# A change to a kernel

A Trainium2 kernel in Tile. Each change is traced through the code before it is run; then its result is given, and at the end why.

## The inputs

From the reference program:

~~~python
D_MODEL = 1024
BATCH = 1
SEQ = 1024
DEPTH = 1
CHUNK = 64
D_POOL = D_MODEL // 2
POOL_WINDOWS = (2, 4, 8, 16)
POOL_GROUPS = len(POOL_WINDOWS)
POOL_GC = D_POOL // POOL_GROUPS
D_MLSTM = D_MODEL // 2
N_HEADS = 4
HEAD_DIM = D_MLSTM // N_HEADS
CONV_K = 4
N_GROUPS = 4
EXPERTS_PER_GROUP = 8
N_EXPERTS = N_GROUPS * EXPERTS_PER_GROUP
TOP_K = 2
D_EXPERT = D_MODEL // 2
MOE_BLOCK = 128
EPS = 1e-6
SPLIT_SIZES = (D_POOL, D_MLSTM, D_MLSTM, D_MLSTM, D_MLSTM, N_HEADS, N_HEADS, D_MODEL, D_MODEL)
N_IN = sum(SPLIT_SIZES)
kernel_name = "hybrid_pool_mlstm_hmoe_block"
_drawn_inputs = setup_inputs
def setup_inputs(seed: int = 0) -> dict:
    key = jax.random.key(seed)
    ks = jax.random.split(key, 24)
    nrm = jax.random.normal
    f32 = jnp.float32
    x = nrm(ks[0], (BATCH, SEQ, D_MODEL), f32)
    g_mix = 1.0 + 0.1 * nrm(ks[1], (DEPTH, D_MODEL), f32)
    w_in = nrm(ks[2], (DEPTH, D_MODEL, N_IN), f32) * D_MODEL ** -0.5
    b_i = 0.1 * nrm(ks[3], (DEPTH, N_HEADS), f32)
    b_f = jnp.linspace(3.0, 6.0, N_HEADS, dtype=f32)[None] + 0.1 * nrm(ks[4], (DEPTH, N_HEADS), f32)
    b_if = jnp.concatenate([b_i, b_f], axis=-1)
    conv_q = nrm(ks[5], (DEPTH, CONV_K, D_MLSTM), f32) * CONV_K ** -0.5
    conv_k = nrm(ks[6], (DEPTH, CONV_K, D_MLSTM), f32) * CONV_K ** -0.5
    g_head = 1.0 + 0.1 * nrm(ks[7], (DEPTH, D_MLSTM), f32)
    w_pool = nrm(ks[8], (DEPTH, POOL_GROUPS, POOL_GC, POOL_GC), f32) * POOL_GC ** -0.5
    pool_scale = 1.0 + 0.1 * nrm(ks[9], (DEPTH, D_POOL), f32)
    w_br_a = nrm(ks[10], (DEPTH, D_POOL, D_MODEL), f32) * D_POOL ** -0.5
    w_br_b = nrm(ks[11], (DEPTH, D_MLSTM, D_MODEL), f32) * D_MLSTM ** -0.5
    w_out = nrm(ks[12], (DEPTH, D_MODEL, D_MODEL), f32) * D_MODEL ** -0.5
    g_ffn = 1.0 + 0.1 * nrm(ks[13], (DEPTH, D_MODEL), f32)
    w_rg = nrm(ks[14], (DEPTH, D_MODEL, N_GROUPS), f32) * D_MODEL ** -0.5
    b_rg = 0.01 * nrm(ks[15], (DEPTH, N_GROUPS), f32)
    w_re = nrm(ks[16], (DEPTH, D_MODEL, N_EXPERTS), f32) * D_MODEL ** -0.5
    b_re = 0.01 * nrm(ks[17], (DEPTH, N_EXPERTS), f32)
    w_e_gate = nrm(ks[18], (DEPTH, N_EXPERTS, D_MODEL, D_EXPERT), f32) * D_MODEL ** -0.5
    w_e_up = nrm(ks[19], (DEPTH, N_EXPERTS, D_MODEL, D_EXPERT), f32) * D_MODEL ** -0.5
    w_e_down = nrm(ks[20], (DEPTH, N_EXPERTS, D_EXPERT, D_MODEL), f32) * D_EXPERT ** -0.5
    g_final = 1.0 + 0.1 * nrm(ks[21], (D_MODEL,), f32)
    return {"x": x, "g_mix": g_mix, "w_in": w_in, "b_if": b_if, "conv_q": conv_q,
            "conv_k": conv_k, "g_head": g_head, "w_pool": w_pool, "pool_scale": pool_scale,
            "w_br_a": w_br_a, "w_br_b": w_br_b, "w_out": w_out, "g_ffn": g_ffn,
            "w_rg": w_rg, "b_rg": b_rg, "w_re": w_re, "b_re": b_re, "w_e_gate": w_e_gate,
            "w_e_up": w_e_up, "w_e_down": w_e_down, "g_final": g_final}
def setup_inputs(seed=0):
    import zlib
    import numpy as np
    out = dict(_drawn_inputs(seed))
    spreads = {}
    factors = {'b_rg': 42.114, 'b_re': 6.237}
    for name, (base, spread) in spreads.items():
        noise = np.random.default_rng([zlib.crc32(name.encode()), seed]).standard_normal(out[name].shape)
        drawn = base * np.exp(spread * noise) if base else spread * noise
        out[name] = __import__('jax').numpy.asarray(drawn.astype(out[name].dtype))
    for name, factor in factors.items():
        out[name] = (out[name] * factor).astype(out[name].dtype)
    return out
~~~

## The kernel

This version passes the check below. Parts that the changes do not touch are left out, as marked.

~~~python
from collections import deque
from contextlib import ExitStack
import concourse.bass as bass
import concourse.tile as tile
from concourse import mybir
from concourse.bass import ds
from concourse.masks import make_identity
from concourse._compat import with_exitstack
F32 = mybir.dt.float32
F32R = mybir.dt.float32r
BF = mybir.dt.bfloat16
I32 = mybir.dt.int32
U32 = mybir.dt.uint32
AF = mybir.ActivationFunctionType
OP = mybir.AluOpType
AX = mybir.AxisListType
P = 128
S = 1024
D = 1024
KT = D // P
TT = S // P
HS = 512
TH = HS // P
DP = 512
H = 4
DH = 128
NE = 32
NG = 4
EG = 8
FE = 512
EPS = 1e-6
BIG = 65536.0
NEG = -1.0e30
C_U, C_Q, C_K, C_V, C_O, C_I, C_F, C_GA, C_GB = 0, 512, 1024, 1536, 2048, 2560, 2564, 2568, 3592
# ... lines 35 to 39 left out
):
    nc = tc.nc
    PSUM = bass.MemoryType.PSUM
    xf = x.rearrange("b s d -> (b s) d")
    of = out.rearrange("b s d -> (b s) d")
# ... lines 45 to 47 left out
    cp = ctx.enter_context(tc.tile_pool(name="cp", bufs=1))
    dram = ctx.enter_context(tc.tile_pool(name="dram", bufs=1, space=bass.MemoryType.DRAM))
    xtd = dram.tile([S, D], F32, name="xtd")
    x1d = dram.tile([HS, D], F32, name="x1d")
    yd = dram.tile([2 * S, D], F32, name="yd")
    def bcast(row, n):
        return bass.AP(tensor=row.tensor, offset=row.offset, ap=[[0, P], [1, n]])
    identf = cp.tile([P, P], F32, name="identf")
    iotaf = cp.tile([P, P], BF, name="iotaf")
    pcol = cp.tile([P, 2], F32, name="pcol")
    nov_i = pcol[0:1, 1:2].bitcast(I32)
    pcol = pcol[:, 0:1]
    gates = cp.tile([P, TT, 2], F32, name="gates")
    eids = cp.tile([P, TT, 2], F32, name="eids")
    ranks = cp.tile([P, TT, 2], F32, name="ranks")
    src = cp.tile([P, NE], I32, name="src")
    dst = cp.tile([P, NE], I32, name="dst")
    dn = ctx.enter_context(ExitStack())
    cd = dn.enter_context(tc.tile_pool(name="cd", bufs=1))
    sm = dn.enter_context(tc.tile_pool(name="sm", bufs=2))
    wp = dn.enter_context(tc.tile_pool(name="wp", bufs=2))
    bxs = ctx.enter_context(ExitStack())
    rp = ctx.enter_context(tc.tile_pool(name="rp", bufs=2, side="right"))
    b8 = ctx.enter_context(tc.tile_pool(name="b8", bufs=4, side="right"))
    bx = bxs.enter_context(tc.tile_pool(name="bx", bufs=6))
    pt = bxs.enter_context(tc.tile_pool(name="pt", bufs=1))
    phs = ctx.enter_context(ExitStack())
    ph = phs.enter_context(tc.tile_pool(name="ph", bufs=1, side="right"))
    pp = dn.enter_context(tc.tile_pool(name="pp", bufs=1, space=PSUM))
    st = {"tk": 0, "every": 4}
    def blk(shape, dt, name):
        return b8.tile(shape, dt, name=name, tag="b8")
    def bl2(shape, dt, name):
        return rp.tile(shape, dt, name=name, tag="b2")
    def blx(shape, dt, name):
        return bx.tile(shape, dt, name=name, tag="bx")
    def t2(shape, dt, name):
        return pt.tile(shape, dt, name=name, tag="t2", bufs=6)
    def t4(t, shape, name, pool=rp, tag="t4"):
        if t % 2 == 0:
            st[tag + name] = pool.tile([P, 2] + shape[1:], F32, name=f"{name}{t}", tag=tag)
        return st[tag + name][:, t % 2]
    def acc(shape, name):
        return pp.tile(shape, F32, name=name, tag="acc", bufs=4)
    def mps(shape, name):
        return pp.tile(shape, F32, name=name, tag="mps", bufs=4)
    xr = [blk([P, 2, D], F32, f"xr{t}") for t in range(2)]
    xr = [xr[t // 2][:, t % 2, :] for t in range(TH)]
    gmixb = cd.tile([P, D], F32, name="gmixb", tag="gb", bufs=2)
    raw0 = [wp.tile([P, 4, 256], F32, name=f"raw0{kh}", tag="raw", bufs=3) for kh in range(2)]
    def vo_src(n, ch, kh):
        c0 = (C_V if n == 0 else C_O) + ch * 256
        return w_in[kh * HS:(kh + 1) * HS, c0:c0 + 256].rearrange("(k p) c -> p k c", p=P)
# ... lines 101 to 107 left out
    epsc = cd.tile([P, 2], F32, name="epsc")
# ... lines 109 to 111 left out
    identb = ph.tile([P, P], BF, name="identb")
    jp = t2([P, P], I32, "jp")
    nc.gpsimd.iota(jp, pattern=[[1, P]], base=0, channel_multiplier=-1)
    maskn = ph.tile([P, P], BF, name="maskn")
    ustrict = cd.tile([P, P], BF, name="ustrict")
    onesb = cd.tile([P, P], BF, name="onesb")
# ... lines 118 to 120 left out
    pcol_i = cd.tile([P, 1], I32, name="pcol_i")
    nc.gpsimd.iota(pcol_i, pattern=[[0, 1]], base=0, channel_multiplier=1)
    gheadb = ph.tile([P, DP], F32, name="gheadb")
    chn = cd.tile([P, 44], F32, name="chn")
    chv = ph.tile([44, P], F32, name="chv")
    bi = ph.tile([H, 2], F32, name="bi")
    wr = cd.tile([P, KT, NG + NE], F32, name="wr")
    brb = cd.tile([P, NG + NE], F32, name="brb")
    def consts():
        nc.gpsimd.tensor_copy(identb, identf)
        nc.gpsimd.tensor_scalar(maskn, jp, 0.0, NEG, op0=OP.is_lt, op1=OP.mult)
        nc.gpsimd.tensor_scalar(ustrict, jp, 0.0, None, op0=OP.is_gt)
        nc.gpsimd.tensor_copy(iotaf, iota_i)
        nc.gpsimd.tensor_copy(pcol, pcol_i)
        for g in range(4):
            for j in range(2 ** (g + 1)):
                nc.gpsimd.memset(rcnt[:, g, j:j + 1] if j + 1 < 2 ** (g + 1) else rcnt[:, g, j:], 1.0 / (j + 1))
    def late_consts():
        for n, sr in ((0, conv_q), (1, conv_k)):
            nc.sync.dma_start(chv[16 * n:16 * n + 16], sr[0].rearrange("j (c p) -> (j c) p", p=P))
        nc.sync.dma_start(chv[32:36], pool_scale[0].rearrange("(c p) -> c p", p=P))
        nc.sync.dma_start(chv[36:44], g_ffn[0].rearrange("(c p) -> c p", p=P))
        nc.sync.dma_start(gheadb, bcast(g_head[0], DP))
        tpc = mps([P, 44], "tpc")
        nc.tensor.transpose(tpc, chv, identf[0:44, 0:44])
        nc.vector.tensor_scalar(chn[:, 0:32], tpc[:, 0:32], 0.5, None, op0=OP.mult)
        nc.vector.tensor_copy(chn[:, 32:44], tpc[:, 32:44])
    for n in range(2):
        nc.sync.dma_start(bi[:, n:n + 1], b_if[0, n * H:(n + 1) * H].rearrange("(h o) -> h o", o=1))
    rcnt = ph.tile([P, 4, 16], F32, name="rcnt")
    def late_consts2():
        wpl_r = t2([P, 4, P], F32, "wplr")
        nc.sync.dma_start(wpl_r, w_pool[0].rearrange("g c d -> c g d"))
        split(wpl_h, wpl_l, wpl_r)
        nc.vector.tensor_scalar(gheadb, gheadb, 0.5, None, op0=OP.mult)
    rst = ph.tile([H, P], F32, name="rst")
    nc.vector.memset(rst, 1.0)
    zhist = ph.tile([P, 8, 3], F32, name="zhist")
    nc.gpsimd.memset(zhist, 0.0)
    uhist = ph.tile([P, 4, 16], F32, name="uhist")
    nc.gpsimd.memset(uhist, 0.0)
    mprev = ph.tile([H, 1], F32, name="mprev")
    nc.gpsimd.memset(mprev, 0.0)
    ohr = cd.tile([P, TT, 2, P], BF, name="ohr")
    enc = cd.tile([P, TT, 2, 3, NE], BF, name="enc")
    nc.gpsimd.memset(enc, 0.0)
    tp1 = cd.tile([P, TT], F32, name="tp1")
    for t in range(TT):
        nc.gpsimd.memset(tp1[:, t:t + 1], float((t + 1) * P))
    prevsum = cd.tile([P, NE], BF, name="prevsum")
    nc.gpsimd.memset(prevsum, 0.0)
    def m2(shape, name):
        return ph.tile(shape, F32, name=name, tag="m2", bufs=5)
    def rsqrt(out_ap, v, shape, pool_name, fast=False, explog=False):
        y = sm.tile(shape, F32, name=pool_name + "y", tag="ny" + str(shape[1]))
        a = sm.tile(shape, F32, name=pool_name + "a", tag="na" + str(shape[1]))
        ti = sm.tile(shape, I32, name=pool_name + "i", tag="ni" + str(shape[1]))
# ... lines 178 to 187 left out
        for it in range(n):
            nc.vector.tensor_tensor(a, y, y, op=OP.mult)
            nc.vector.scalar_tensor_tensor(a, a, -0.5, v, op0=OP.mult, op1=OP.mult)
            nc.vector.scalar_tensor_tensor(out_ap if it == n - 1 else y, a, 1.5, y, op0=OP.add, op1=OP.mult)
    def split(hi, lo, src, eng=nc.vector):
        nc.scalar.activation(hi, src, AF.Copy)
        eng.tensor_tensor(lo, src, hi.bitcast(F32), op=OP.subtract)
    def wpiece(src, shape, name, raw=None, eng=nc.vector):
        if raw is None:
            raw = wp.tile([P] + shape, F32, name=name + "r", tag="raw", bufs=3)
            nc.sync.dma_start(raw, src)
        hi = wp.tile([P] + shape, F32R, name=name + "h", tag="whi", bufs=2)
        lo = wp.tile([P] + shape, F32R, name=name + "l", tag="wlo", bufs=2)
        split(hi, lo, raw, eng)
        return hi, lo
    def wcol(w, c0, nk, name):
        return wpiece(w.rearrange("(k p) c -> p k c", p=P)[:, :, c0:c0 + P], [nk, P], name)
    wpl_h = ph.tile([P, 4, P], F32R, name="wpl_h")
    wpl_l = ph.tile([P, 4, P], F32R, name="wpl_l")
    def mm3(o, ah, al, bh, bl, first, last):
        nc.tensor.matmul(o, ah, bh, start=first, stop=False)
        nc.tensor.matmul(o, ah, bl, start=False, stop=False)
        nc.tensor.matmul(o, al, bh, start=False, stop=last)
    queue = deque()
    def bg(*items):
        queue.extend(items)
    def tick():
        st["tk"] += 1
        if queue and st["tk"] >= st["every"]:
            st["tk"] = 0
            c = queue.popleft()
            c[0](*c[1:])
    def flush():
        while queue:
            c = queue.popleft()
            c[0](*c[1:])
    man = ctx.enter_context(ExitStack())
    man.enter_context(tc.manual_schedule(engines={mybir.EngineType.PE}))
    def p0(hf, t):
        g = hf * TH + t
        if t == 0:
            if hf:
                st["gmix"] = cd.tile([P, D], F32, name="gmixb1", tag="gb", bufs=2)
# ... lines 231 to 237 left out
        else:
            xt = wp.tile([P, D], F32, name=f"x{g}", tag="raw", bufs=3)
            nc.sync.dma_start(xt, xf[g * P:(g + 1) * P])
        xn = t4(t, [P, D], f"xn{hf}")
        ss = sm.tile([P, 1], F32, name=f"ss{g}", tag="ss")
        nc.scalar.activation(xn, xt, AF.Square, accum_out=ss)
        rs = sm.tile([P, 1], F32, name=f"rs{g}", tag="rs")
# ... lines 245 to 247 left out
        else:
            r0_ = sm.tile([P, 1], F32, name=f"r0{g}", tag="ny1")
            a0 = sm.tile([P, 1], F32, name=f"a0{g}", tag="na1")
# ... lines 251 to 263 left out
    def p0t(hf, t):
        g = hf * TH + t
        xn = st["xn", t]
        for i in range(2):
            tp = mps([P, 4, P], f"htp{g}{i}")
            for k in range(4):
                kk = 4 * i + k
                nc.tensor.transpose(tp[:, k, :], xn[:, kk * P:(kk + 1) * P], identf)
            split(st["hh", hf][i][:, :, t * P:(t + 1) * P], st["hl", hf][i][:, :, t * P:(t + 1) * P], tp)
    def zT(hf, o, piece, mid=()):
        wh, wl = piece
        hh, hl = st["hh", hf], st["hl", hf]
        for k in range(KT):
            mm3(o, wh[:, k, :], wl[:, k, :], hh[k // 4][:, k % 4, :], hl[k // 4][:, k % 4, :], k == 0, k == KT - 1)
            tick()
            for km, c in mid:
                if km == k:
                    c[0](*c[1:])
    def u_if(hf):
        raw = ph.tile([P, KT, 8], F32, name=f"ifr{hf}", tag="ifr", bufs=1)
        nc.sync.dma_start(raw, w_in.rearrange("(k p) c -> p k c", p=P)[:, :, C_I:C_I + 8])
        ifh = wp.tile([P, KT, P], F32R, name=f"ifh{hf}", tag="whi", bufs=2)
        ifl = wp.tile([P, KT, P], F32R, name=f"ifl{hf}", tag="wlo", bufs=2)
# ... lines 287 to 297 left out
    def if_chain(hf):
# ... lines 299 to 301 left out
        nc.scalar.activation(e_s, e_s, AF.Exp, scale=-1.0)
# ... lines 303 to 312 left out
        rows = ph.tile([P, HS], F32, name=f"rows{hf}", tag="rows")
        if hf == 0:
            nc.gpsimd.memset(rows, 0.0)
        r_s = ph.tile([H, HS], F32, name=f"r_s{hf}", tag="r_s")
# ... lines 317 to 331 left out
    def u_cols(hf):
# ... lines 333 to 336 left out
        acol = ph.tile([P, TH, H], F32, name=f"acol{hf}", tag="acol")
        nc.vector.tensor_copy(acol, ctp[:, :, 0:H])
        ecol = ph.tile([P, TH, 68], F32, name=f"ecol{hf}", tag="ecol")
        nc.scalar.activation(ecol, ctp[:, :, 32:100], AF.Exp)
        wst = ph.tile([P, TH, H], F32, name=f"wst{hf}", tag="wst")
        nc.vector.tensor_scalar(wst, ecol[:, :, 64:68], DH ** -0.5, None, op0=OP.mult)
        wint = ph.tile([P, TH, H], F32, name=f"wint{hf}", tag="wint")
        nc.vector.tensor_copy(wint, ecol[:, :, 0:H])
        st["acol"], st["ecol"], st["wst"], st["wint"] = acol, ecol, wst, wint
    def u_dec(hf):
        decp = mps([P, TH * H], f"decp{hf}")
        nc.tensor.matmul(decp, identf[:, P - 1:P].to_broadcast([P, P]), st["wint"].rearrange("p c h -> p (c h)"),
                         start=True, stop=True)
        dec = ph.tile([P, TH, H], F32, name=f"dec{hf}", tag="dec")
        nc.vector.tensor_copy(dec.rearrange("p c h -> p (c h)"), decp)
        st["dec"] = dec
# ... lines 353 to 363 left out
        def wj(j):
            c = 16 * n + 4 * j + h
            return chn[:, c:c + 1]
# ... lines 367 to 382 left out
        def part(kh, t, piece):
            wh, wl = piece
            ts = slice(t * P, (t + 1) * P)
            for k in range(4):
                mm3(o[t // 2][:, t % 2, :], hh[kh][:, k, ts], hl[kh][:, k, ts], wh[:, k, :], wl[:, k, :],
                    kh == 0 and k == 0 and t % 2 == 0, kh == 1 and k == 3 and t % 2 == 1)
                if k % 2:
                    tick()
# ... lines 391 to 423 left out
    def ml_w(hf, c):
        g = hf * TH + c
        cs = slice(c * P, (c + 1) * P)
        wps = mps([P, H, P], f"wps{g}")
        nc.tensor.matmul(wps, identb, maskn[:, None, :].to_broadcast([P, H, P]), start=True, stop=False)
        for h in range(H):
            nc.tensor.matmul(wps[:, h, :], identf[0:H, h:h + 1].to_broadcast([H, P]), st["r"][:, cs],
                             start=False, stop=h == H - 1)
        wgt = m2([P, H, P], f"wgt{g}")
        for h in range(H):
            nc.scalar.activation(wgt[:, h, :], wps[:, h, :], AF.Exp, bias=st["acol"][:, c, h:h + 1])
        st["wgt", c] = wgt
    def ml_s(hf, c):
        g = hf * TH + c
        cs = slice(c * P, (c + 1) * P)
        qT, kT = st["qk"]
        sps = mps([P, H, P], f"sps{g}")
        for h in range(H):
            nc.tensor.matmul(sps[:, h, :], kT[:, h, cs], qT[:, h, cs], start=True, stop=True)
        pm = m2([P, H, P], f"pm{g}")
        nc.vector.scalar_tensor_tensor(pm, sps, DH ** -0.5, st["wgt", c], op0=OP.mult, op1=OP.mult)
        st["pm", c] = pm
    def ml_k(hf, c):
        g = hf * TH + c
        cs = slice(c * P, (c + 1) * P)
        qT, kT = st["qk"]
        ktp = mps([P, H, P], f"ktp{g}")
        for h in range(H):
            nc.tensor.transpose(ktp[:, h, :], kT[:, h, cs], identf)
        kw = m2([P, H, P], f"kw{g}")
        nc.vector.tensor_tensor(kw, ktp, st["wst"][:, c, :][:, :, None].to_broadcast([P, H, P]), op=OP.mult)
        st["kw", c] = kw
# ... lines 456 to 480 left out
    def ml_u(hf, c, h2):
# ... lines 482 to 484 left out
        if h2 == 0:
            st["C", g] = ph.tile([P, H, 130], F32, name=f"C{g}", tag="C", bufs=2)
# ... lines 487 to 498 left out
    def ml_h(hf, c):
        g = hf * TH + c
        nm = st["nm", c]
        sb = ph.tile([P, H, 6], F32, name=f"st{g}", tag="st", bufs=2)
        mv = ph.tile([P, H, 2], F32, name=f"mv{g}", tag="mv", bufs=2)
# ... lines 504 to 508 left out
        den = ph.tile([P, H, 1], F32, name=f"den{g}", tag="den", bufs=2)
# ... lines 510 to 512 left out
        vr = ph.tile([P, H], F32, name=f"vr{g}", tag="vr", bufs=2)
# ... lines 514 to 516 left out
        sc = ph.tile([P, H], F32, name=f"sc{g}", tag="sc", bufs=2)
# ... lines 518 to 525 left out
    def ml_c(hf, c):
        g = hf * TH + c
        cs = slice(c * P, (c + 1) * P)
        if c == 0:
            st["hmh"] = blx([P, H, HS], F32R, f"hmh{hf}")
            st["hml"] = blx([P, H, HS], F32R, f"hml{hf}")
        hps = mps([P, H, P], f"hps{g}")
        for h in range(H):
            nc.tensor.transpose(hps[:, h, :], st["hm", c][:, h, :], identf)
        split(st["hmh"][:, :, cs], st["hml"][:, :, cs], hps)
# ... lines 536 to 561 left out
    def u_po(hf, g):
        dh, dl = st["d", g]
        po = acc([P, HS], f"po{hf}{g}")
        mm3(po, wpl_h[:, g, :], wpl_l[:, g, :], dh, dl, True, True)
        psc = chn[:, 32 + g:33 + g]
        plh, pll = st["plh"], st["pll"]
        nc.scalar.activation(plh[:, g, :], po, AF.Copy, scale=psc)
        nc.vector.scalar_tensor_tensor(pll[:, g, :], po, psc, plh[:, g, :].bitcast(F32), op0=OP.mult, op1=OP.subtract)
    def branch(o, piece, j, sh, sl):
        wh, wl = piece
        for k in (3, 2, 1, 0):
            mm3(o, wh[:, k, j * P:(j + 1) * P], wl[:, k, j * P:(j + 1) * P], sh[:, k, :], sl[:, k, :], k == 3, k == 0)
            tick()
    def brpiece(w, c, name):
        return wpiece(w[:, c * 256:(c + 1) * 256].rearrange("(k p) c -> p k c", p=P), [4, 256], name)
# ... lines 577 to 585 left out
        nc.scalar.activation(th, o, AF.Tanh, scale=0.5)
# ... lines 587 to 589 left out
    def u_gb(hf, c):
# ... lines 591 to 599 left out
        nc.scalar.activation(th, o, AF.Tanh, scale=0.5)
# ... lines 601 to 607 left out
        split(st["mgh", c // 4][:, c % 4, :], st["mgl", c // 4][:, c % 4, :], mt)
    def perm(ap):
        return ap.rearrange("p (c q k) -> p c k q", c=2, k=4)
    def p4_start(hf):
        st["gffn"] = cd.tile([P, D], F32, name=f"gffnb{hf}", tag="gb", bufs=2)
# ... lines 613 to 619 left out
        if hf:
            st["gffnp"] = cd.tile([P, D], F32, name="gffnp", tag="gb", bufs=2)
            nc.gpsimd.tensor_copy(st["gffnp"].rearrange("p (c k q) -> p c k q", c=2, k=4), perm(st["gffn"]))
            x1p = [r1.tile([P, 2, D], F32, name=f"x1{hf}{i}") for i in range(2)]
# ... lines 624 to 630 left out
        st["ssq"] = sm.tile([P, TH, 2], F32, name=f"ssq{hf}", tag="ssq", bufs=1)
    def finish(hf, t, ch, o):
        g = hf * TH + t
        x1 = st["x1", hf][t]
        xs = x1[:, ch * 512:(ch + 1) * 512]
        nc.vector.scalar_tensor_tensor(xs, o, 0.5, xs, op0=OP.mult, op1=OP.add)
        sq = sm.tile([P, 512], BF, name=f"fsq{g}{ch}", tag="fsq", bufs=1)
        nc.scalar.activation(sq, xs, AF.Square, accum_out=st["ssq"][:, t, ch:ch + 1])
        if ch == 1 and hf == 0:
            nc.sync.dma_start(x1d[g * P:(g + 1) * P], x1)
    def rt_tr(hf, t, k2):
        g = hf * TH + t
        if k2 == 0:
            if not hf:
                st["xT", t] = t4(t, [P, KT, P], f"xqT{hf}")
            elif t == 1:
                st["xT", t] = wp.tile([P, KT, P], F32, name=f"xqT{g}", tag="raw", bufs=3)
            else:
                st["xT", t] = cd.tile([P, KT, P], F32, name=f"xqT{g}", tag="gb", bufs=2)
# ... lines 650 to 653 left out
    def rt_lg(gr, t):
        hf, t0, n = gr
        if t == t0:
            st["lp", t0] = pp.tile([P, n, NG + NE], F32, name=f"lp{hf}{t0}", tag="acc", bufs=4)
        for k in range(KT):
            nc.tensor.matmul(st["lp", t0][:, t - t0, :], st["xT", t][:, k, :], wr[:, k, :], start=k == 0, stop=k == KT - 1)
    def wo_src(ch, kk):
        return w_out[kk * 256:(kk + 1) * 256, ch * 512:(ch + 1) * 512].rearrange("(k p) c -> p k c", p=P)
    def wo_piece(hf, ch, kk, n=0):
        return wpiece(wo_src(ch, kk), [2, 512], f"wo{hf}{ch}{kk}{n}")
    def wo_mm(hf, ch, kk, piece, t, first, last):
        if first:
            st["oo", t] = acc([P, 512], f"wo{hf}{ch}{t}")
# ... lines 667 to 674 left out
        if last:
            finish(hf, t, ch, st["oo", t])
    def b3(ap, shape):
        return ap.to_broadcast(shape)
    def drain(*gens):
        gens = list(gens)
        while gens:
            for g in list(gens):
                if next(g, g) is g:
                    gens.remove(g)
    def rt_rs(gr):
        hf, t0, n = gr
        ssq = st["ssq"]
        rv = sm.tile([P, n], F32, name=f"frv{hf}{t0}", tag=f"frv{hf * t0}", bufs=1)
        nc.vector.tensor_tensor(rv, ssq[:, t0:t0 + n, 0], ssq[:, t0:t0 + n, 1], op=OP.add)
        nc.vector.tensor_scalar(rv, rv, 1.0 / D, EPS, op0=OP.mult, op1=OP.add)
        rs = sm.tile([P, n], F32, name=f"frs{hf}{t0}", tag=f"frs{hf * t0}", bufs=1)
        rsqrt(rs, rv, [P, n], f"fn{hf}{t0}", explog=False)
        for t in range(n):
            st["rs", t0 + t] = rs[:, t:t + 1]
# ... lines 695 to 710 left out
    def half_tile(gr, shape, dt, name):
        hf, t0, n = gr
        if t0 == 0:
            st[name] = sm.tile([P, TH] + shape, dt, name=f"{name}{hf}", tag=name, bufs=1)
        return st[name][:, t0:t0 + n]
    def rt_top(gr):
# ... lines 717 to 723 left out
            nc.vector.scalar_tensor_tensor(lg[:, t, 4:], lp[:, t, :], st["rs", t0 + t], brb, op0=OP.mult, op1=OP.add)
# ... lines 725 to 740 left out
        for t in range(n):
            nc.vector.scalar_tensor_tensor(
                el[:, t, :].rearrange("p (a b) -> p a b", b=EG), b3(pen[:, t, :, None], [P, NG, EG]), NEG,
                lg[:, t, 8:].rearrange("p (a b) -> p a b", b=EG), op0=OP.mult, op1=OP.add)
        yield
        e8 = half_tile(gr, [8], F32, "e8")
# ... lines 747 to 766 left out
    def rt_rank_mm(gr):
        hf, t0, n = gr
        both = st["rt", t0][5]
        rp = mps([P, n, NE], f"rp{hf}{t0}")
        for t in range(n):
            nc.tensor.matmul(rp[:, t, :], onesb, prevsum, start=True, stop=False)
            for t_ in range(t):
                nc.tensor.matmul(rp[:, t, :], onesb, both[:, t_, :], start=False, stop=False)
            nc.tensor.matmul(rp[:, t, :], ustrict, both[:, t, :], start=False, stop=True)
        st["rp", t0] = rp
    def rt_enc(gr, act=False):
        hf, t0, n = gr
        hg = slice(hf * TH + t0, hf * TH + t0 + n)
        eh, both = st["rt", t0][4:]
        if act:
            nc.scalar.activation(enc[:, hg, :, 0, :], eh, AF.Copy, scale=pcol)
            nc.scalar.activation(enc[:, hg, :, 2, :], eh, AF.Copy, scale=float((hf * TH + t0 + 1) * P))
            nc.scalar.activation(enc[:, hg, 1, 1, :], eh[:, :, 1, :], AF.Copy)
            return
        nc.vector.tensor_scalar(enc[:, hg, :, 0, :], eh, pcol, None, op0=OP.mult)
        nc.vector.tensor_tensor(enc[:, hg, :, 2, :], eh, b3(tp1[:, hg, None, None], [P, n, 2, NE]), op=OP.mult)
        nc.vector.tensor_copy(enc[:, hg, 1, 1, :], eh[:, :, 1, :])
    def rt_prev(gr):
        hf, t0, n = gr
        for t in range(n):
            nc.vector.tensor_tensor(prevsum, prevsum, st["rt", t0][5][:, t, :], op=OP.add)
            yield
    def rt_rank(gr):
        hf, t0, n = gr
        hg = slice(hf * TH + t0, hf * TH + t0 + n)
        eh = st["rt", t0][4]
        rj = half_tile(gr, [2, NE], F32, "rj")
        nc.vector.tensor_tensor(rj, eh, b3(st["rp", t0][:, :, None, :], [P, n, 2, NE]), op=OP.mult)
        yield
        nc.vector.reduce_sum(ranks[:, hg, :], rj, axis=AX.X)
        yield
        nc.vector.tensor_tensor(ohr[:, hg], b3(iotaf[:, None, None, :], [P, n, 2, P]), b3(ranks[:, hg, :, None], [P, n, 2, P]),
                                op=OP.is_equal)
    def rt_xq(gr, t, pool=()):
        hf = gr[0]
        g = hf * TH + t
        xq = wp.tile([P, 2, 4, P], F32, name=f"xq{g}", tag="raw", bufs=3) if hf else t4(t, [P, 2, 4, P], f"xq{hf}")
        x1 = st["x1", hf][t]
        if len(pool) == 2:
            nc.scalar.activation(xq, perm(x1), AF.Copy, scale=st["rs", t])
            nc.gpsimd.tensor_tensor(xq, xq, st["gffnp"].rearrange("p (c k q) -> p c k q", c=2, k=4), op=OP.mult)
        else:
            for c in range(2):
                if c in pool:
                    nc.scalar.activation(xq[:, c], perm(x1)[:, c], AF.Copy, scale=st["rs", t])
                    nc.gpsimd.tensor_tensor(xq[:, c], xq[:, c], st["gffnp"].rearrange("p (c k q) -> p c k q", c=2, k=4)[:, c],
                                            op=OP.mult)
                else:
                    gp = st["gffnp"].rearrange("p (c k q) -> p c k q", c=2, k=4) if hf else perm(st["gffn"])
                    nc.vector.scalar_tensor_tensor(xq[:, c], perm(x1)[:, c], st["rs", t], gp[:, c], op0=OP.mult, op1=OP.mult)
        nc.sync.dma_start(xtd[g * P:(g + 1) * P], xq.rearrange("p c k q -> p (c k q)"))
    def rt_gate(hf):
        hg = slice(hf * TH, (hf + 1) * TH)
        lg, g8, e8, ef = st["lg"], st["g8"], st["e8"], st["ef"]
        ng = sm.tile([P, TH, 4], F32, name=f"ng{hf}", tag="ng", bufs=1)
        ge = sm.tile([P, TH, NG], F32, name=f"ge{hf}", tag="ge", bufs=1)
        q = [ng[:, :, i:i + 1] for i in range(4)]
        eng = nc.gpsimd if hf else nc.vector
        eng.tensor_tensor(ge, lg[:, :, 4:8], b3(g8[:, :, 0:1], [P, TH, NG]), op=OP.subtract)
        eng.tensor_tensor(q[1], e8[:, :, 1:2], e8[:, :, 0:1], op=OP.subtract)
        nc.scalar.activation(ge, ge, AF.Exp)
# ... lines 833 to 842 left out
        eng.tensor_tensor(q[0], q[0], q[3], op=OP.mult)
        eng.tensor_tensor(gates[:, hg, 0:1], q[0], q[1], op=OP.add)
        eng.tensor_tensor(gates[:, hg, 1:2], q[2], gates[:, hg, 0:1], op=OP.subtract)
    RING = (("t4", 2, 0), ("b2", 1, 0), ("r0", 3, 1), ("b2", 1, 0), ("r1", 6, 1), ("b8", 4, 2), ("rawm", 1, 3))
    ring = [(tag, pool) for tag, n, pool in RING for _ in range(n)]
    RA = len(ring)
    raws = {}
    order = []
    for e in range(NE + 1):
        if e < NE:
            order += [(e, c) for c in range(4)]
        if e:
            order += [(e - 1, 4), (e - 1, 5)]
    where = {ec: n for n, ec in enumerate(order)}
    def rawslot(n, shape, name):
        tag, pool = ring[n % RA]
        pool = rp if pool == 0 else b8 if pool == 2 else mp if pool == 3 else r0 if tag == "r0" else r1
        return pool.tile(shape, F32, name=name, tag=tag, bufs=2 if pool is rp else dict((a, b) for a, b, _ in RING)[tag])
    def load(n, q=nc.sync):
        e, c = order[n]
        if c < 4:
            w = w_gate if c < 2 else w_up
            srcap = w[e, (c % 2) * 512:(c % 2) * 512 + 512, :].rearrange("(p k) f -> p k f", k=4)
            raws[n] = raws.get(n) or rawslot(n, [P, 4, FE], f"rw{n}")
        else:
            srcap = w_down[e, (c - 4) * 256:(c - 4) * 256 + 256, :].rearrange("(p k) f -> p k f", k=2)
            raws[n] = raws.get(n) or rawslot(n, [P, 4, FE], f"rw{n}")
        dst_ = raws[n] if c < 4 else raws[n].rearrange("p a b -> p (a b)").rearrange("p (a b) -> p a b", a=2)
        q.dma_start(dst_, srcap)
    def run(*calls):
        for c in calls:
            c[0](*c[1:])
    for hf in range(2):
# ... lines 876 to 897 left out
            def rank0():
                rt_rank_mm(gr)
                rt_enc(gr)
                drain(rt_rank(gr))
                drain(rt_prev(gr))
# ... lines 903 to 928 left out
        for c in range(KT):
            u_gb(hf, c)
            if hf:
                if c == 0:
                    phs.close()
                    r0 = ctx.enter_context(tc.tile_pool(name="r0", bufs=1, side="right", reuse_waits="tile"))
# ... lines 935 to 940 left out
        if hf:
            bxs.close()
            r1 = ctx.enter_context(tc.tile_pool(name="r1", bufs=1, side="right", reuse_waits="tile"))
        p4_start(hf)
        for ch in range(2):
            pcs = []
            for kk in range(4):
                pcs.append(wo_piece(hf, ch, kk))
                for t in range(TH - hf * ch):
                    wo_mm(hf, ch, kk, pcs[kk], t, kk == 0, kk == 3)
# ... lines 951 to 964 left out
    st["f1"] = sm.tile([P, 6], F32, name="f1", tag="f1", bufs=1)
# ... lines 966 to 968 left out
    vman.enter_context(tc.manual_schedule(engines={mybir.EngineType.DVE, mybir.EngineType.SP}))
# ... lines 970 to 983 left out
    def rs_xq():
        yield from rt_rs1(t)
        yield
        rt_xq(gb_, t, (1,))
        load(16)
# ... lines 989 to 991 left out
    def after():
        yield from rt_prev(gc_)
        yield from rt_rank(ga_)
        yield from rt_rank(gc_)
    drain(rt_top(gb_), after())
    both = st["rt", t][5]
    def decode(idp, n, src, dst, f):
        nc.vector.tensor_scalar(f, idp[:, 0, :], 0.0, BIG, op0=OP.is_equal, op1=OP.mult)
        nc.vector.scalar_tensor_tensor(src, idp[:, 0, :], -float(P), f, op0=OP.add, op1=OP.add)
        nc.vector.scalar_tensor_tensor(dst, idp[:, 1, :], float(S), src, op0=OP.mult, op1=OP.add)
    rt_rank_mm(gb_)
    rt_enc(gb_, True)
# ... lines 1004 to 1014 left out
    decode(idp, NE, src, dst, sm.tile([P, NE], F32, name="idf", tag="idf", bufs=1))
    nbi = sm.tile([P, NE], I32, name="nbi", tag="nbi", bufs=1)
    nbf = nbi.bitcast(F32)
    cum = cp.tile([P, NE], F32, name="cum")
# ... lines 1019 to 1026 left out
    mp = mo.enter_context(tc.tile_pool(name="mp", bufs=1, reuse_waits="tile"))
    mq = mo.enter_context(tc.tile_pool(name="mq", bufs=1, space=PSUM, reuse_waits="tile"))
    early = {}
    def mt(shape, dt, name, tag, bufs):
        if early.get(tag):
            return early[tag].pop(0)
        return mp.tile(shape, dt, name=name, tag=tag, bufs=bufs)
    ov = {}
    for tag, shape, dt, bufs in (("xy", [D], F32, 4), ("xl", [2, FE], F32, 1), ("xh", [KT, P], F32, 1), ("hp", [2, 2, P], F32, 1),
                                 ("hh", [4, P], F32, 1), ("hl", [4, P], F32, 1), ("whi", [FE], F32R, 4),
                                 ("rawm", [4, FE], F32, 1), ("wlo", [FE], F32R, 4)):
        ts = [mp.tile([P] + shape, dt, name=f"{tag}_{n}", tag=tag, bufs=bufs) for n in range(bufs)]
# ... lines 1039 to 1048 left out
    def next_xy():
        nxy[0] += 1
        return xy[nxy[0] % 4]
    nc.gpsimd.memset(xy[1], 0.0)
    def gather(e):
        xgs[e] = next_xy()
        nc.gpsimd.indirect_dma_start(out=xgs[e], out_offset=None, in_=xtd,
                                     in_offset=bass.IndirectOffsetOnAxis(ap=src[:, e:e + 1], axis=0),
                                     bounds_check=S - 1, oob_is_err=False)
    def xtrans(e):
        xg = xgs[e]
        xh = mt([P, KT, P], F32R, f"xh{e}", "xh", 1)
        xl = mt([P, KT, P], F32R, f"xl{e}", "xl", 1)
        for k2 in range(2):
            tp = mq.tile([P, 4, P], F32, name=f"tp{e}{k2}", tag="tr", bufs=2)
            for k in range(4):
                nc.tensor.transpose(tp[:, k, :], xg[:, (4 * k2 + k) * P:(4 * k2 + k + 1) * P], identf)
            split(xh[:, 4 * k2:4 * k2 + 4, :], xl[:, 4 * k2:4 * k2 + 4, :], tp)
        st["x", e] = (xh, xl)
    def piece(ec, k, ld=True):
        if (ec, k) in pre:
            return pre.pop((ec, k))
        n = where[ec]
        if ld and k == 0 and n + RA < 6 * NE:
            load(n + RA)
        hi = mt([P, FE], F32R, f"wh{n}{k}", "whi", 4)
        lo = mt([P, FE], F32R, f"wl{n}{k}", "wlo", 4)
        split(hi, lo, raws[n][:, k, :])
        return hi, lo
    def gate_up(e, n, mid=None):
        xh, xl = st["x", e]
        o = mq.tile([P, FE], F32, name=f"gu{e}{n}", tag="gu", bufs=4)
        for c in range(2):
            for k in range(4):
                wh, wl = piece((e, 2 * n + c), k)
                kk = 4 * c + k
                mm3(o, xh[:, kk, :], xl[:, kk, :], wh, wl, kk == 0, kk == KT - 1)
                if mid and kk == 3:
                    mid[0](*mid[1:])
        return o
    def glu(e, og, ou):
        hp = mt([P, 2, 2, P], F32, f"hp{e}", "hp", 1)
        nc.scalar.activation(hp, og.rearrange("p (c q k) -> p c k q", c=2, k=2), AF.Silu)
        nc.vector.tensor_tensor(hp, hp, ou.rearrange("p (c q k) -> p c k q", c=2, k=2), op=OP.mult)
        st["hp", e] = hp
    def htrans(e):
        hp = st["hp", e]
        tp = mq.tile([P, 4, P], F32, name=f"th{e}", tag="tr", bufs=2)
        for k in range(4):
            nc.tensor.transpose(tp[:, k, :], hp[:, k // 2, k % 2, :], identf)
        hh = mt([P, 4, P], F32R, f"hh{e}", "hh", 1)
        hl = mt([P, 4, P], F32R, f"hl{e}", "hl", 1)
        split(hh, hl, tp)
        st["h", e] = (hh, hl)
    scat = []
    def down(e):
        hh, hl = st["h", e]
        yo = [mq.tile([P, 512], F32, name=f"y{e}{n}", tag="yo", bufs=2) for n in range(2)]
        for c in range(2):
            for k in range(2):
                kk = 2 * c + k
                for n in range(2):
                    wh, wl = piece((e, 4 + c), 2 * k + n)
                    mm3(yo[n], hh[:, kk, :], hl[:, kk, :], wh, wl, kk == 0, kk == 3)
        ys = next_xy()
        for n in range(2):
            nc.scalar.activation(ys[:, n * 512:(n + 1) * 512], yo[n], AF.Copy)
        return ys
    def scatter(e, ys):
        sc = nc.gpsimd.indirect_dma_start(out=yd, out_offset=bass.IndirectOffsetOnAxis(ap=dst[:, e:e + 1], axis=0),
                                          in_=ys, in_offset=None, bounds_check=2 * S - 1, oob_is_err=False)
        for o_ in scat:
            tc.declare_no_dep(sc.ins, o_.ins, reason="rows of other slots")
        scat.append(sc)
        return sc
    spm = ctx.enter_context(ExitStack())
    spm.enter_context(tc.manual_schedule(engines={mybir.EngineType.SP, mybir.EngineType.Pool}))
# ... lines 1126 to 1133 left out
    with tc.For_i(0, nov, 1) as it:
# ... lines 1135 to 1140 left out
        nc.vector.tensor_scalar(le, cum, itf, None, op0=OP.is_le)
        nc.vector.reduce_sum(ebs[:, 0:1], le, axis=AX.X)
        nc.vector.tensor_scalar(oe_i, ebs[0:1, 0:1], float(NE - 1), None, op0=OP.min)
        nc.vector.tensor_tensor(le, le, cum, op=OP.mult)
        nc.vector.reduce_max(ebs[:, 1:2], le, axis=AX.X)
        nc.vector.tensor_tensor(ebs[:, 1:2], itf, ebs[:, 1:2], op=OP.subtract)
        nc.vector.tensor_scalar(ebs[:, 1:2], ebs[:, 1:2], 1.0, float(P), op0=OP.add, op1=OP.mult)
        nc.vector.tensor_scalar(em, eids, ebs[:, 0:1], None, op0=OP.is_equal)
        nc.vector.tensor_scalar(rk, ranks, ebs[:, 1:2], None, op0=OP.subtract)
        oidp = mq.tile([P, 2, 1], F32, name="oidp", tag="tr", bufs=2)
# ... lines 1151 to 1162 left out
        nc.vector.memset(xg, 0.0)
        nc.gpsimd.indirect_dma_start(out=xg, out_offset=None, in_=xtd,
                                     in_offset=bass.IndirectOffsetOnAxis(ap=osrc[:, 0:1], axis=0),
                                     bounds_check=S - 1, oob_is_err=False)
        xT = ov["xh"]
        for k2 in range(2):
            tp = mq.tile([P, 4, P], F32, name="otp", tag="tr", bufs=2)
# ... lines 1170 to 1176 left out
        for n, w in ((0, w_gate), (1, w_up)):
            o = mq.tile([P, FE], F32, name=f"ogu{n}", tag="gu", bufs=4)
            for c in range(2):
                for half in range(2):
# ... lines 1181 to 1184 left out
                    for k in range(2):
                        kk = 4 * c + 2 * half + k
                        nc.tensor.matmul(o, xT[:, kk, :], wt[:, k, :], start=kk == 0, stop=kk == KT - 1)
            ps.append(o)
        hp = ov["hp"]
        nc.scalar.activation(hp, ps[0].rearrange("p (c q k) -> p c k q", c=2, k=2), AF.Silu)
        nc.vector.tensor_tensor(hp, hp, ps[1].rearrange("p (c q k) -> p c k q", c=2, k=2), op=OP.mult)
        tp = mq.tile([P, 4, P], F32, name="otp", tag="tr", bufs=2)
# ... lines 1193 to 1196 left out
        yo = [mq.tile([P, 512], F32, name=f"oy{n}", tag="yo", bufs=2) for n in range(2)]
# ... lines 1198 to 1207 left out
        for n in range(2):
            nc.vector.tensor_copy(ys[:, n * 512:(n + 1) * 512], yo[n])
        nc.gpsimd.indirect_dma_start(out=yd, out_offset=bass.IndirectOffsetOnAxis(ap=odst[:, 0:1], axis=0),
                                     in_=ys, in_offset=None, bounds_check=2 * S - 1, oob_is_err=False)
    man = ctx.enter_context(ExitStack())
    man.enter_context(tc.manual_schedule(engines={mybir.EngineType.PE}))
# ... lines 1214 to 1220 left out
    def y_lo(t):
        return nc.sync.dma_start(zs[t], yd[2 * t * P:(2 * t + 2) * P].rearrange("(a p) d -> p a d", p=P))
    def z_lo(t):
        for a in range(2):
            nc.vector.scalar_tensor_tensor(zs[t][:, a, :], zs[t][:, a, :], gates[:, 2 * t + a, 0:1], x1s[t][:, a, :],
                                           op0=OP.mult, op1=OP.add)
    for e in range(NE + 1):
        if e < NE:
            og = gate_up(e, 0, (htrans, e - 1) if e else None)
            glu(e, og, gate_up(e, 1))
# ... lines 1231 to 1234 left out
        else:
            htrans(e - 1)
        if e == NE:
            zs = [rawslot(6 * NE + t, [P, 2, D], f"z{t}") for t in range(TH)]
            yhi = [rawslot(6 * NE + 4 + t, [P, 2, D], f"yh{t}") for t in range(TH)]
            spare = rawslot(6 * NE + 8, [P, 2, D], "spare")
            gfb = rawslot(6 * NE + 9, [P, D], "gfb")
            nc.sync.dma_start(spare[0:1, 0, :], g_final.rearrange("(o d) -> o d", o=1))
            x1s = []
            for t in range(2):
                x1s.append(rawslot(6 * NE + 10 + t, [P, 2, D], f"x1r{t}"))
                nc.sync.dma_start(x1s[t], x1d[2 * t * P:(2 * t + 2) * P].rearrange("(a p) d -> p a d", p=P))
            x1s += st["x1p", 1]
            lo_reads = [y_lo(t) for t in range(TH)]
        if e:
            ys = down(e - 1)
            sc = scatter(e - 1, ys)
    for r_ in lo_reads:
        tc.declare_no_dep(sc.ins, r_.ins, reason="the last expert is no token's lower one")
    for n in range(2):
        gp = mq.tile([P, 512], F32, name=f"gfp{n}", tag="gu", bufs=4)
        nc.tensor.matmul(gp, identf[0:1, 0:1].to_broadcast([1, P]), spare[0:1, 0, n * 512:(n + 1) * 512], start=True, stop=True)
        nc.scalar.activation(gfb[:, n * 512:(n + 1) * 512], gp, AF.Copy)
    man.close()
    sm = ctx.enter_context(tc.tile_pool(name="smf", bufs=1))
    fin = sm.tile([P, 4 * TT + 2], F32, name="fin")
    ss, rs, na, vh = [fin[:, i * TT:(i + 1) * TT] for i in range(4)]
    epsf, warm = fin[:, 4 * TT:4 * TT + 1], fin[:, 4 * TT + 1:4 * TT + 2]
    nc.gpsimd.memset(epsf, EPS)
    nc.scalar.activation(warm, gfb[:, D - 1:D], AF.Square)
    nc.scalar.activation(warm, warm, AF.Sqrt)
    def y_hi(t):
        nc.sync.dma_start(yhi[t], yd[S + 2 * t * P:S + (2 * t + 2) * P].rearrange("(a p) d -> p a d", p=P))
    def zy(g):
        return zs[g // 2][:, g % 2, :], yhi[g // 2][:, g % 2, :]
    def fin_m(g):
        z, y = zy(g)
        nc.vector.scalar_tensor_tensor(z, y, gates[:, g, 1:2], z, op0=OP.mult, op1=OP.add)
    def fin_q(g):
        nc.scalar.activation(x1s[0][:, g % 2, :], zy(g)[0], AF.Square, accum_out=ss[:, g:g + 1])
    def fin_z(g):
        z, y = zy(g)
        nc.gpsimd.tensor_tensor(y, z, gfb, op=OP.mult)
    def fin_s(t):
        gs = slice(2 * t, 2 * t + 2)
        nc.scalar.activation(rs[:, gs], ss[:, gs], AF.Sqrt, scale=1.0 / D, bias=epsf)
    def fin_r(t):
        gs = slice(2 * t, 2 * t + 2)
        r, n, v = rs[:, gs], na[:, gs], vh[:, gs]
        nc.vector.reciprocal(r, r)
        nc.vector.tensor_scalar(v, ss[:, gs], -0.5 / D, -0.5 * EPS, op0=OP.mult, op1=OP.add)
        nc.vector.tensor_tensor(n, r, r, op=OP.mult)
        nc.vector.tensor_tensor(n, n, v, op=OP.mult)
        nc.vector.scalar_tensor_tensor(r, n, 1.5, r, op0=OP.add, op1=OP.mult)
    def fin_c(g):
        y = zy(g)[1]
        nc.scalar.activation(y, y, AF.Copy, scale=rs[:, g:g + 1])
    def fin_o(g):
        z, y = zy(g)
        nc.vector.scalar_tensor_tensor(y, z, rs[:, g:g + 1], gfb, op0=OP.mult, op1=OP.mult)
    def fin_d(t, a):
        g = 2 * t + a
        nc.sync.dma_start(of[g * P:(g + 1) * P], yhi[t][:, a, :])
    fs = ctx.enter_context(ExitStack())
    fs.enter_context(tc.manual_schedule(engines={mybir.EngineType.DVE, mybir.EngineType.Activation, mybir.EngineType.Pool}))
    for t in range(TH):
        y_hi(t)
    for t in range(TH):
        z_lo(t)
    steps = dict(m=fin_m, q=fin_q, z=fin_z, s=fin_s, r=fin_r, c=fin_c, o=fin_o)
    for w_ in 'm0 q0 m1 z1 q1 s0 m2 q2 z2 r0 c1 m3 o0 q3 z3 s1 m4 r1 q4 c2 m5 q5 z5 s2 m6 c3 q6 z6 r2 m7 q7 o4 s3 c5 r3 c6 o7'.split():
        steps[w_[0]](int(w_[1]))
    for t in range(TH):
        for a in range(2):
            fin_d(t, a)
_INS = ['x', 'g_mix', 'w_in', 'b_if', 'conv_q', 'conv_k', 'g_head', 'w_pool', 'pool_scale', 'w_br_a', 'w_br_b',
        'w_out', 'g_ffn', 'w_rg', 'b_rg', 'w_re', 'b_re', 'w_e_gate', 'w_e_up', 'w_e_down', 'g_final']
_OUTS = [((1, 1024, 1024), 'float32')]
def kernel(**inputs):
# ... lines 1314 to 1320 left out
    for name in _INS:
        a = _np.ascontiguousarray(inputs[name])
        arrays[f"in_{name}_dram"] = a
        args.append(nc.dram_tensor(f"in_{name}_dram", a.shape, _mybir.dt.from_np(a.dtype), kind="ExternalInput").ap())
    for i, (shape, dtype) in enumerate(_OUTS):
        dt = _mybir.dt.from_np(_np.dtype(dtype))
        args.append(nc.dram_tensor(f"out_{i}_dram", shape, dt, kind="ExternalOutput").ap())
# ... lines 1328 to 1332 left out
~~~

## The check

Each version is built for the chip and then run in the instruction-level simulator with its race detector on. The run must end, and the outputs must be finite and agree with the reference within bounds. A version can fail by a data race, a semaphore race, a deadlock, NaN or inf, wrong values, a read of memory that it has not written, or a refusal by the build. The simulator fills memory that was never written with NaN and refuses most reads of bytes that still belong to an earlier tile. Tile gives a tile its slot at its first write; tiles of one tag take their slots in the order in which the code first writes them, while other ready work may be reordered; a deadlock over slots is found when the kernel is built.

## Change 1, to the kernel above

~~~diff
--- before.py
+++ after.py
@@ -847,6 +847,7 @@
     ring = [(tag, pool) for tag, n, pool in RING for _ in range(n)]
     RA = len(ring)
     raws = {}
+    EORD = [g * EG + i for i in range(EG) for g in range(NG)]
     order = []
     for e in range(NE + 1):
         if e < NE:
@@ -859,7 +860,8 @@
         pool = rp if pool == 0 else b8 if pool == 2 else mp if pool == 3 else r0 if tag == "r0" else r1
         return pool.tile(shape, F32, name=name, tag=tag, bufs=2 if pool is rp else dict((a, b) for a, b, _ in RING)[tag])
     def load(n, q=nc.sync):
-        e, c = order[n]
+        p_, c = order[n]
+        e = EORD[p_]
         if c < 4:
             w = w_gate if c < 2 else w_up
             srcap = w[e, (c % 2) * 512:(c % 2) * 512 + 512, :].rearrange("(p k) f -> p k f", k=4)
@@ -1053,7 +1055,7 @@
     def gather(e):
         xgs[e] = next_xy()
         nc.gpsimd.indirect_dma_start(out=xgs[e], out_offset=None, in_=xtd,
-                                     in_offset=bass.IndirectOffsetOnAxis(ap=src[:, e:e + 1], axis=0),
+                                     in_offset=bass.IndirectOffsetOnAxis(ap=src[:, EORD[e]:EORD[e] + 1], axis=0),
                                      bounds_check=S - 1, oob_is_err=False)
     def xtrans(e):
         xg = xgs[e]
@@ -1115,7 +1117,7 @@
             nc.scalar.activation(ys[:, n * 512:(n + 1) * 512], yo[n], AF.Copy)
         return ys
     def scatter(e, ys):
-        sc = nc.gpsimd.indirect_dma_start(out=yd, out_offset=bass.IndirectOffsetOnAxis(ap=dst[:, e:e + 1], axis=0),
+        sc = nc.gpsimd.indirect_dma_start(out=yd, out_offset=bass.IndirectOffsetOnAxis(ap=dst[:, EORD[e]:EORD[e] + 1], axis=0),
                                           in_=ys, in_offset=None, bounds_check=2 * S - 1, oob_is_err=False)
         for o_ in scat:
             tc.declare_no_dep(sc.ins, o_.ins, reason="rows of other slots")
@@ -1219,38 +1221,43 @@
         pre[((0, 0), n)] = piece((0, 0), n, False)
     xtrans(0)
     def y_lo(t):
-        return nc.sync.dma_start(zs[t], yd[2 * t * P:(2 * t + 2) * P].rearrange("(a p) d -> p a d", p=P))
-    def z_lo(t):
-        for a in range(2):
-            nc.vector.scalar_tensor_tensor(zs[t][:, a, :], zs[t][:, a, :], gates[:, 2 * t + a, 0:1], x1s[t][:, a, :],
-                                           op0=OP.mult, op1=OP.add)
+        lo_reads.append(nc.sync.dma_start(zs[t], yd[2 * t * P:(2 * t + 2) * P].rearrange("(a p) d -> p a d", p=P)))
+    def z_lo(g):
+        t, a = g // 2, g % 2
+        nc.vector.scalar_tensor_tensor(zs[t][:, a, :], zs[t][:, a, :], gates[:, g, 0:1], x1s[t][:, a, :],
+                                       op0=OP.mult, op1=OP.add)
+    lo_reads, low = [], [4, 5, 6, 7]
     for e in range(NE + 1):
         if e < NE:
             og = gate_up(e, 0, (htrans, e - 1) if e else None)
+            if e == NE - 1:
+                z_lo(low.pop(0))
             glu(e, og, gate_up(e, 1))
             if e + 2 < NE:
                 gather(e + 2)
             if e + 1 < NE:
                 xtrans(e + 1)
+            if e >= NE - 2:
+                z_lo(low.pop(0))
         else:
             htrans(e - 1)
-        if e == NE:
+        if e == NE - NG + 1:
             zs = [rawslot(6 * NE + t, [P, 2, D], f"z{t}") for t in range(TH)]
-            yhi = [rawslot(6 * NE + 4 + t, [P, 2, D], f"yh{t}") for t in range(TH)]
-            spare = rawslot(6 * NE + 8, [P, 2, D], "spare")
-            gfb = rawslot(6 * NE + 9, [P, D], "gfb")
+            for t in (2, 3):
+                y_lo(t)
+            x1s = [rawslot(6 * NE + 4 + t, [P, 2, D], f"x1r{t}") for t in range(2)] + st["x1p", 1]
+            for t in range(2):
+                y_lo(t)
+                nc.sync.dma_start(x1s[t], x1d[2 * t * P:(2 * t + 2) * P].rearrange("(a p) d -> p a d", p=P))
+            spare = rawslot(6 * NE + 6, [P, 2, D], "spare")
+            gfb = rawslot(6 * NE + 7, [P, D], "gfb")
             nc.sync.dma_start(spare[0:1, 0, :], g_final.rearrange("(o d) -> o d", o=1))
-            x1s = []
-            for t in range(2):
-                x1s.append(rawslot(6 * NE + 10 + t, [P, 2, D], f"x1r{t}"))
-                nc.sync.dma_start(x1s[t], x1d[2 * t * P:(2 * t + 2) * P].rearrange("(a p) d -> p a d", p=P))
-            x1s += st["x1p", 1]
-            lo_reads = [y_lo(t) for t in range(TH)]
+            yhi = [rawslot(6 * NE + 8 + t, [P, 2, D], f"yh{t}") for t in range(TH)]
         if e:
             ys = down(e - 1)
             sc = scatter(e - 1, ys)
-    for r_ in lo_reads:
-        tc.declare_no_dep(sc.ins, r_.ins, reason="the last expert is no token's lower one")
+            for r_ in lo_reads:
+                tc.declare_no_dep(sc.ins, r_.ins, reason="the last expert of a group is no token's lower one")
     for n in range(2):
         gp = mq.tile([P, 512], F32, name=f"gfp{n}", tag="gu", bufs=4)
         nc.tensor.matmul(gp, identf[0:1, 0:1].to_broadcast([1, P]), spare[0:1, 0, n * 512:(n + 1) * 512], start=True, stop=True)
@@ -1272,9 +1279,6 @@
         nc.vector.scalar_tensor_tensor(z, y, gates[:, g, 1:2], z, op0=OP.mult, op1=OP.add)
     def fin_q(g):
         nc.scalar.activation(x1s[0][:, g % 2, :], zy(g)[0], AF.Square, accum_out=ss[:, g:g + 1])
-    def fin_z(g):
-        z, y = zy(g)
-        nc.gpsimd.tensor_tensor(y, z, gfb, op=OP.mult)
     def fin_s(t):
         gs = slice(2 * t, 2 * t + 2)
         nc.scalar.activation(rs[:, gs], ss[:, gs], AF.Sqrt, scale=1.0 / D, bias=epsf)
@@ -1286,9 +1290,6 @@
         nc.vector.tensor_tensor(n, r, r, op=OP.mult)
         nc.vector.tensor_tensor(n, n, v, op=OP.mult)
         nc.vector.scalar_tensor_tensor(r, n, 1.5, r, op0=OP.add, op1=OP.mult)
-    def fin_c(g):
-        y = zy(g)[1]
-        nc.scalar.activation(y, y, AF.Copy, scale=rs[:, g:g + 1])
     def fin_o(g):
         z, y = zy(g)
         nc.vector.scalar_tensor_tensor(y, z, rs[:, g:g + 1], gfb, op0=OP.mult, op1=OP.mult)
@@ -1299,10 +1300,10 @@
     fs.enter_context(tc.manual_schedule(engines={mybir.EngineType.DVE, mybir.EngineType.Activation, mybir.EngineType.Pool}))
     for t in range(TH):
         y_hi(t)
-    for t in range(TH):
-        z_lo(t)
-    steps = dict(m=fin_m, q=fin_q, z=fin_z, s=fin_s, r=fin_r, c=fin_c, o=fin_o)
-    for w_ in 'm0 q0 m1 z1 q1 s0 m2 q2 z2 r0 c1 m3 o0 q3 z3 s1 m4 r1 q4 c2 m5 q5 z5 s2 m6 c3 q6 z6 r2 m7 q7 o4 s3 c5 r3 c6 o7'.split():
+    for g in low + [0, 1, 2, 3]:
+        z_lo(g)
+    steps = dict(m=fin_m, q=fin_q, s=fin_s, r=fin_r, o=fin_o)
+    for w_ in 'm0 q0 m1 q1 s0 m2 q2 r0 o0 m3 q3 s1 o1 m4 q4 r1 o2 m5 q5 s2 o3 m6 q6 r2 o4 m7 q7 s3 o5 r3 o6 o7'.split():
         steps[w_[0]](int(w_[1]))
     for t in range(TH):
         for a in range(2):
~~~

### Trace

1. The hunks, in order.
   - `EORD` is a new Python list of 32 expert ids.
   - `load` maps its position through `EORD`; this changes only the DRAM source.
   - `gather` and `scatter` pick columns of `src` and `dst` through `EORD`.
   - `y_lo` appends to `lo_reads`; `z_lo` now takes one g; `low` starts as [4,5,6,7].
   - The main loop gains three `z_lo` calls on DVE. The tail tiles move from e == 32 to e == 29, with new ring numbers.
   - `declare_no_dep` towards `lo_reads` now follows every scatter.
   - `fin_z` and `fin_c` go, and the step string uses only `fin_o`.

2. The permutation. `[g * EG + i for i in range(EG) for g in range(NG)]` gives 0, 8, 16, 24, 1, 9, ... At position 14 it gives 19, and at positions 28 to 31 it gives 7, 15, 23, 31. Each id appears once. Do weights, tokens and outputs agree? At p = 1, `load` fetches expert 8, `gather` uses `src[:, 8:9]` and `scatter` uses `dst[:, 8:9]`. The keys `st["x", e]`, `st["h", e]`, `where` and `raws` stay positional. The early `load(16)` also goes through the mapped function. `EORD` is defined before `load`. The overflow loop derives a real id from `cum` and `ebs` and runs before the main loop, so its numbering is unaffected. This closes.

3. Can scatters 28 to 31 write rows that `y_lo` reads? The reads cover `yd[2 * t * P:(2 * t + 2) * P]`, rows 0 to 1023. `dst` is `idp[:, 1, :]` times S plus `src`, so second-slot rows start at 1024, and an empty slot carries BIG = 65536, outside `bounds_check=2 * S - 1`. `rt_top` adds `pen` times NEG per group of EG before `e8`, which points to both experts lying in one group; `rt_gate` takes a single top group from `g8[:, :, 0:1]`. The original reason states that expert 31 is never a lower expert, so slot 0 holds the smaller id. With both ids in one group, ids 7, 15, 23 and 31 cannot be the smaller. Parts of `rt_top` are left out; the printed lines agree with this.

4. Do the reads come after all other scatters? At e = 28 the code issues scatter(27). At e = 29 = NE - NG + 1 the block runs before `down(28)` and scatter(28). So 0 to 27 precede the four reads in the code and keep their dependency. Positions 28 to 31 are released by `for r_ in lo_reads:`, which is empty before e = 29 and holds four reads from then on. Scatters 28 to 31 have no declaration against `y_hi`, which is issued after the loop, so rows 1024 to 2047 still wait for them. The `scat` declarations between scatters are unchanged: a row belongs to one token and one slot.

5. Ring slots. RA = 2+1+3+1+6+4+1 = 18, and 192 mod 18 = 12. Tiles 192 to 195 (z) take indices 12 to 15: r1, b8, b8, b8. Tiles 196 and 197 (x1r) take b8 and rawm; 198 and 199 (spare, gfb) take t4 twice; 200 to 203 (yhi) take b2, r0, r0, r0. All are 8 KiB a partition or less, the size of `[P, 4, FE]`, so no tag grows.

6. Are the remaining weight loads already on SP? In `order`, position e begins at 4 + 6(e - 1): 172 for e = 29, with (28,4) and (28,5) at 176 and 177. `n + RA < 6 * NE` last holds at n = 173, inside `gate_up(29, 0)`, which issues load 191. Every weight load therefore precedes the block in the code.

7. First writes in the block run zs[2], zs[3], zs[0], x1s[0], zs[1], x1s[1], spare. In b8 the order is 194, 195, 196, 193, although the `rawslot` calls go 193, 194, 195, 196. Does that matter? Slots go at first write; the outgoing b8 tiles are 175, 176, 177, 178, used by `gate_up(29, 1)`, `down(28)` twice and `gate_up(30, 0)`. So zs[2] needs only work already in the code; zs[3] and x1s[0] wait for `down(28)`; zs[1] waits for `gate_up(30, 0)`. The r1 slot of zs[0] was 174, used in `gate_up(29, 1)`. x1s[1] waits for 179, spare for the t4 tiles of 180 and 181.

8. Could those waits form a cycle? `down(28)` needs loads 176 and 177 and PE, ACT and DVE work; none needs a DMA after load 191. Pool has gather(31) before scatter(28), and neither waits for SP's tail, because the scatter's edges to the reads are removed. No cycle.

9. The DVE additions. z_lo(4) comes at e = 30 after `xtrans(31)`; z_lo(5) at e = 31 between the two `gate_up` calls; z_lo(6) after that. `low` then holds [7]. Is every operand defined? `zs` and `x1s` are bound at e = 29. Groups 4 and 5 use zs[2] and x1s[2], the first tile of `st["x1p", 1]`; 6 uses zs[3] and x1s[3]. `x1p` is printed as a list, so the `+` is legal; its storing line in `p4_start` is left out. z_lo(4) and z_lo(5) wait on y_lo(2), hence on scatter(27); z_lo(6) on `down(28)`. All precede it, so even strict DVE order does not lock. Its operands are SBUF, with a [P,1] scalar.

10. The tail. `low + [0, 1, 2, 3]` is [7, 0, 1, 2, 3], so each of the eight groups is formed once. x1s[0] is overwritten by `fin_q` only after z_lo(0) and z_lo(1) read it; Tile records that WAR.

11. The step string has m, q and o for 0 to 7 and s and r for 0 to 3. First trip: m0 q0 m1 q1 s0, r0, then o0. Middle: m3 q3 s1, r1, then o2; q4 q5 s2, r2, then o4. Last: q7 s3 r3 o6 o7. `fin_o` computes z * rs * gfb for every g, the value the removed Pool multiply and ACT scale produced together. Nothing else used those functions. yhi is written by `y_hi`, consumed by m, rewritten by o and stored by `fin_d`. gfb is filled by ACT from spare after the loop, before `fin_o`.

12. Stale gather rows. Unfilled rows of an xy tile keep earlier contents. The `next_xy` sequence is unchanged by the permutation, and such rows have out-of-range `dst`. The initialization of the other xy tiles lies in left-out lines and the tile order did not move.

13. Weighing: no fault followed. The riskiest new access is the low-half read of `yd` beside scatters 28 to 31; the `EORD` order, which puts each group's last expert there, closes it, with the e = 29 placement after scatter(27). The forecast is a pass, with residual doubt on the unprinted part of `rt_top`.

Verdict before the run: it passes the check (chance of passing: 86 in 100).

### Result

The version passed the check.

## Why change 1 passed

A near version failed with a data race:

~~~text
RaceCondition: Single-core race (core 0)
READ(yd_62) without proper synchronization with prior op WRITE(yd_62) that updates DMASW3_49 to 128, but this READ only waited on DMASW3_49 >= 112. Both are SDMA packets (numbered per (queue, engine) ring, over the whole run, in the order their producers registered them): prior is packet #57 on SWDGE queue 0 (qPoolDynamic) engine 3; current is packets on HWDGE queue of SP (qSPDynamicHW) engines 0,1,2,3,4,5,6,7,8,9,10,11,12,13,14,15 (#337 on engine 0): different DMA queues, and nothing but a waited semaphore orders packets across queues. Remedy: wait the earlier DMA's semaphore before issuing t [cut]
[cut]
~~~

From that version to this one:

~~~diff
--- before.py
+++ after.py
@@ -1242,9 +1242,4 @@
         else:
             htrans(e - 1)
-        if e:
-            ys = down(e - 1)
-            sc = scatter(e - 1, ys)
-            for r_ in lo_reads:
-                tc.declare_no_dep(sc.ins, r_.ins, reason="the last expert of a group is no token's lower one")
         if e == NE - NG + 1:
             zs = [rawslot(6 * NE + t, [P, 2, D], f"z{t}") for t in range(TH)]
@@ -1255,11 +1250,13 @@
                 y_lo(t)
                 nc.sync.dma_start(x1s[t], x1d[2 * t * P:(2 * t + 2) * P].rearrange("(a p) d -> p a d", p=P))
-            for o_ in scat[NE - NG:]:
-                for r_ in lo_reads:
-                    tc.declare_no_dep(r_.ins, o_.ins, reason="the last expert of a group is no token's lower one")
             spare = rawslot(6 * NE + 6, [P, 2, D], "spare")
             gfb = rawslot(6 * NE + 7, [P, D], "gfb")
             nc.sync.dma_start(spare[0:1, 0, :], g_final.rearrange("(o d) -> o d", o=1))
             yhi = [rawslot(6 * NE + 8 + t, [P, 2, D], f"yh{t}") for t in range(TH)]
+        if e:
+            ys = down(e - 1)
+            sc = scatter(e - 1, ys)
+            for r_ in lo_reads:
+                tc.declare_no_dep(sc.ins, r_.ins, reason="the last expert of a group is no token's lower one")
     for n in range(2):
         gp = mq.tile([P, 512], F32, name=f"gfp{n}", tag="gu", bufs=4)
~~~

The place most likely to break is the low-half read of `yd` at position 29, while the last experts of the groups still scatter. The passing code puts the block `if e == NE - NG + 1:` before `ys = down(e - 1)`. Scatters 0 to 27 are therefore ahead of the four `y_lo` reads and keep their dependencies. Scatters 28 to 31 come after, released by `tc.declare_no_dep(sc.ins, r_.ins, ...)`. They carry experts 7, 15, 23 and 31, never a token's lower expert, so they write rows from 1024 up while the reads cover rows 0 to 1023.

The near version issued scatter(28) before the reads, then released it with `tc.declare_no_dep(r_.ins, o_.ins, ...)` over `scat[NE - NG:]`. That makes the read the later access. Its message has the read waiting for 112 on a lane whose earlier write raises it to 128, one 16-step short. The pair is likely a `y_lo` read and an earlier scatter: scatter(28), the only scatter in that slice when the loop ran, writes rows from 1024 up.

The deciding rule comes from the message: a read of rows of `yd` that an earlier scatter wrote must be ordered after that write by a waited semaphore. The code's row ranges suggest no shared bytes between the `y_lo` reads and scatters 28 to 31.

The trace in hindsight. The forecast was right. Steps 3 and 4 decided it: disjoint rows, and the block placed after scatter(27) but before scatter(28).

Step 7 is false in "spare to the t4 tiles of 180 and 181": `spare` is tile 198, ring index 0, so it follows tile 180 only; 181 is the predecessor of `gfb`, tile 199. Step 3 is loose in "an empty slot carries BIG = 65536": the printed `decode` also adds `-float(P)`, so an empty slot holds 65408, which is still outside the bound.

The other counts hold on recount, among them 192 mod 18 = 12, position 29 starting at 172, and load 191 issued at n = 173. Steps 3, 9 and 12 rested partly on left-out lines: `rt_top`, the storing of `x1p`, and the clearing of the xy tiles. The pass settles these doubts for this input in the simulator.

To carry over. When reads of a scattered DRAM tensor are moved ahead of the last scatters and the pair is released with `declare_no_dep`, check which of the two is issued first, as well as that the rows are disjoint. Here releasing the read from scatter(28), issued before it, likely also dropped its wait for an earlier scatter; in the passing code the reads come before scatter(28) and keep their dependencies on scatters 0 to 27.
